# A change to a kernel

A Trainium2 kernel in Tile for eight cores. Each change is traced through the code before it is run; then its result is given, and at the end why.

## The inputs

From the reference program:

~~~python
D_MODEL = 1024
BATCH = 1
SEQ = 512
DEPTH = 2
GRID_W = 64
ROPE_THETA = 10000.0
Q_BLOCK = 128
EPS = 1e-6
N_MIXERS = 2
N_MEM = 256
MEM_HEADS = 4
MEM_HEAD_DIM = 128
MEM_W = MEM_HEADS * MEM_HEAD_DIM
MLA_HEADS = 8
MLA_Q_RANK = 384
MLA_KV_RANK = 256
MLA_NOPE = 128
MLA_ROPE = 64
MLA_V = 128
MLA_IN_W = MLA_Q_RANK + MLA_KV_RANK + MLA_ROPE
GQA_HEADS = 8
GQA_KV_HEADS = 2
GQA_HEAD_DIM = 128
GQA_Q_W = GQA_HEADS * GQA_HEAD_DIM
GQA_KV_W = GQA_KV_HEADS * GQA_HEAD_DIM
GQA_IN_W = GQA_Q_W + 2 * GQA_KV_W
MIX_W = MLA_HEADS * MLA_V + MEM_W
D_FF = -(-8 * D_MODEL // (3 * 256)) * 256
kernel_name = "hybrid_mla_gqa_memory_encoder"
_drawn_inputs = setup_float32
def setup_float32(seed: int = 0) -> dict:
    key = jax.random.key(0)
    ks = iter(jax.random.split(key, 32))
    n_mla = (DEPTH + 1) // 2
    n_gqa = DEPTH // 2
    def w(shape, fan_in):
        return jax.random.normal(next(ks), shape, jnp.float32) * (fan_in ** -0.5)
    def gain(shape):
        return 1.0 + 0.05 * jax.random.normal(next(ks), shape, jnp.float32)
    return {
        "x": jax.random.normal(next(ks), (BATCH, SEQ, D_MODEL), jnp.float32),
        "mem": jax.random.normal(next(ks), (BATCH, N_MEM, D_MODEL), jnp.float32),
        "mem_norm": gain((D_MODEL,)),
        "norm_mix": gain((DEPTH, D_MODEL)),
        "norm_ffn": gain((DEPTH, D_MODEL)),
        "w_out": w((DEPTH, MIX_W, D_MODEL), MIX_W),
        "w_mem_kv": w((DEPTH, D_MODEL, 2 * MEM_W), D_MODEL),
        "memq_norm": gain((DEPTH, MEM_HEAD_DIM)),
        "memk_norm": gain((DEPTH, MEM_HEAD_DIM)),
        "w_gate_up": w((DEPTH, D_MODEL, 2 * D_FF), D_MODEL),
        "w_down": w((DEPTH, D_FF, D_MODEL), D_FF),
        "mla_w_in": w((n_mla, D_MODEL, MLA_IN_W + MEM_W), D_MODEL),
        "mla_q_a_norm": gain((n_mla, MLA_Q_RANK)),
        "mla_w_q_b": w((n_mla, MLA_Q_RANK, MLA_HEADS * (MLA_NOPE + MLA_ROPE)), MLA_Q_RANK),
        "mla_kv_a_norm": gain((n_mla, MLA_KV_RANK)),
        "mla_w_kv_b": w((n_mla, MLA_KV_RANK, MLA_HEADS * (MLA_NOPE + MLA_V)), MLA_KV_RANK),
        "mla_q_norm": gain((n_mla, MLA_NOPE + MLA_ROPE)),
        "mla_k_norm": gain((n_mla, MLA_NOPE + MLA_ROPE)),
        "gqa_w_in": w((n_gqa, D_MODEL, GQA_IN_W + MEM_W), D_MODEL),
        "gqa_q_norm": gain((n_gqa, GQA_HEAD_DIM)),
        "gqa_k_norm": gain((n_gqa, GQA_HEAD_DIM)),
    }
def setup_float32(seed=0):
    import zlib
    import numpy as np
    out = dict(_drawn_inputs(seed))
    spreads = {}
    factors = {'mem_norm': 8.0,
     'norm_mix': 5.588,
     'memq_norm': 8.0,
     'memk_norm': 8.0,
     'mla_q_a_norm': 8.0,
     'mla_kv_a_norm': 8.0,
     'mla_q_norm': 8.0,
     'mla_k_norm': 8.0,
     'gqa_q_norm': 8.0,
     'gqa_k_norm': 8.0}
    for name, (base, spread) in spreads.items():
        noise = np.random.default_rng([zlib.crc32(name.encode()), seed]).standard_normal(out[name].shape)
        drawn = base * np.exp(spread * noise) if base else spread * noise
        out[name] = __import__('jax').numpy.asarray(drawn.astype(out[name].dtype))
    for name, factor in factors.items():
        out[name] = (out[name] * factor).astype(out[name].dtype)
    return out
def setup_inputs():
    return {k: jnp.asarray(v).astype(jnp.bfloat16) for k, v in setup_float32(0).items()}
~~~

## The kernel

This version passes the check below. Parts that the changes do not touch are left out, as marked.

~~~python
import numpy as np
import concourse.bass as bass
from concourse import mybir
from concourse.masks import make_identity
ALL = ("core_a", "core_b", "hbm")
F32 = mybir.dt.float32
F32R = mybir.dt.float32r
F16 = mybir.dt.float16
BF = mybir.dt.bfloat16
I32 = mybir.dt.int32
A = mybir.AluOpType
ACT = mybir.ActivationFunctionType
X = mybir.AxisListType.X
ET = mybir.EngineType
GROUPS = [list(range(8))]
EPS = 1e-6
def input_shard_spec():
    return {
        "x": (None, ALL, None),
        "mla_w_q_b": (None, None, ALL),
        "mla_w_kv_b": (None, None, ALL),
        "w_down": (None, ALL, None),
    }
SHARE = {}
for _tag, _names in {
    "A": "allcq allp0 allp1", "B": "mhl allsa", "Bh": "mg32 allh0 allh1", "C": "kq part0 part1 allsb", "E": "wm0 tab1",
    "F": "memt wm1", "G": "allkv acts0 payk acts1", "H": "sqk sqk1", "I": "sqq allkv1", "J": "xg0 qpt sqq1",
    "K": "allmq allr0 allr1", "N": "xT0 x2_0 x2_1", "O": "x1_0 x1_1", "sqx": "sqx0 sqx1 sq1", "xh": "xh0 xh1 xg1",
    "cat": "cat0 cat1", "rf": "rf0 rf1", "r2": "rd0 rd1", "vf": "vf0 vf1", "ao": "ao0 ao1", "xo": "xo tg fina",
    "xhl": "xhl finb", "tc_": "sqc t1_1", "tm": "tm_a paymq payq1", "tq": "tq t1_0", "allk": "allk allq1", "vt": "vt0 vt1",
    "q1": "t2_0 t2_1", "cg32": "cg32 k1", "x3b": "sqkm x3b",
}.items():
    for _n in _names.split():
        SHARE[_n] = _tag
def _rope_tables(dim):
    pos = np.arange(512)
    row, col = (pos // 64).astype(np.float32), (pos % 64).astype(np.float32)
    ad = dim // 2
    inv = np.float32(10000.0) ** (-np.arange(0, ad, 2, dtype=np.float32) / np.float32(ad))
    ar, ac = row[:, None] * inv, col[:, None] * inv
    c = np.concatenate([np.cos(ar), np.cos(ar), np.cos(ac), np.cos(ac)], 1)
    s = np.concatenate([-np.sin(ar), np.sin(ar), -np.sin(ac), np.sin(ac)], 1)
    return c.T.astype(np.float32), s.T.astype(np.float32)
def _partner(d, w):
    return d ^ w
def kernel(tc, ins, outs):
    nc = tc.nc
    V, S, P, T = nc.vector, nc.scalar, nc.gpsimd, nc.tensor
    pid = nc.sync.partition_id()
    cm, sm = _rope_tables(64)
    cg, sg = _rope_tables(128)
    d_mla = nc.inline_tensor(np.concatenate([cm, sm], 0), name="rope_mla")
    d_gqa = nc.inline_tensor(np.concatenate([cg, sg], 1).astype(np.float16), name="rope_gqa")
    perm = np.zeros((128, 256), np.float16)
# ... lines 55 to 60 left out
    with tc.sbuf_pool(name="w", bufs=1) as wp, tc.sbuf_pool(name="a", bufs=1) as ap, \
         tc.sbuf_pool(name="r", bufs=2) as rp, tc.psum_pool(name="ps", bufs=8) as pp, \
         tc.manual_schedule(engines={ET.PE, ET.Activation, ET.DVE, ET.SP}):
        def psum(dt=F32):
            n = 512 if dt == F32 else 1024
            return pp.tile([128, n], dt, name="ps", tag="ps")
        def sb(shape, dt, name):
            return ap.tile(shape, dt, name=name, tag=SHARE.get(name, name))
        def bc(ap2, n):
            return ap2.unsqueeze(2).to_broadcast([ap2.shape[0], ap2.shape[1], n])
        def mid(ap2, n):
            return ap2.unsqueeze(1).to_broadcast([ap2.shape[0], n, ap2.shape[1]])
        dma = nc.sync.dma_start
        xo = sb([128, 1024], BF, "xo")
        dma(out=xo[0:64, :], in_=ins["x"][0])
        G0 = sb([16, 128], BF, "G0")
        S.dma_start(out=G0[:], in_=ins["norm_mix"].rearrange("l (k p) -> (l k) p", p=128))
        junk = sb([128, 1024], BF, "junk")
        P.memset(junk[:], 0.0)
        G1 = sb([8, 128], BF, "G1")
        G2 = sb([32, 128], BF, "G2")
        V.memset(G1[:], 0.0)
        gcol = {("mix", 0): 40, ("mix", 1): 48}
        fill = {0: 0, 1: 0}
        def grow(eng, g, names, ap_, n, w=128):
            o = fill[g]
            eng(out=(G1, G2)[g][o:o + n, 0:w], in_=ap_)
            fill[g] += n
            for name, c in names:
                gcol[name] = o + c + (32 if g == 0 else 0)
        win0 = wp.tile([128, 8, 1280], BF, name="win0", tag="W2")
        src = ins["mla_w_in"][0].rearrange("(k p) n -> p k n", p=128)
        dma(out=win0[:, :, 0:320], in_=src[:, :, 384:704])
        grow(dma, 0, [("kva", 0)], ins["mla_kv_a_norm"][0].rearrange("(k p) -> k p", p=128), 2)
        grow(S.dma_start, 0, [("qa", 0)], ins["mla_q_a_norm"][0].rearrange("(k p) -> k p", p=128), 3)
        grow(S.dma_start, 0, [("qpe", 0)], ins["mla_q_norm"][:, 128:192], 1, 64)
        grow(S.dma_start, 0, [("kpe", 0)], ins["mla_k_norm"][:, 128:192], 1, 64)
        warm = sb([1, 2], F32, "warm")
        V.memset(warm[:], 0.0)
        S.activation(out=warm[:], in_=warm[:], func=ACT.Exp)
        dma(out=win0[:, :, 384:768], in_=src[:, :, 0:384])
        perms = sb([128, 2, 128], F16, "perms")
        dma(out=perms[:], in_=d_perm[:, :].rearrange("p (a n) -> p a n", a=2))
        tm_o = sb([128, 64], F32, "tm_o")
        dma(out=tm_o[:], in_=d_mla[:, bass.ds(pid * 64, 64)])
        wkv = wp.tile([128, 2, 256], BF, name="wkv")
        dma(out=wkv[:], in_=ins["mla_w_kv_b"][0].rearrange("(k p) n -> p k n", p=128))
        wq = wp.tile([128, 3, 256], BF, name="wq")
        dma(out=wq[:, :, 0:192], in_=ins["mla_w_q_b"][0].rearrange("(k p) n -> p k n", p=128))
        memt = sb([128, 2, 1024], BF, "memt")
        dma(out=memt[:], in_=ins["mem"][0].rearrange("(t p) n -> p t n", p=128))
        grow(dma, 1, [("mem", 0)], ins["mem_norm"].rearrange("(k p) -> k p", p=128), 8)
        grow(dma, 1, [(("ffn", 0), 0), (("ffn", 1), 8)], ins["norm_ffn"].rearrange("l (k p) -> (l k) p", p=128), 16)
        grow(dma, 1, [("memq", 0)], ins["memq_norm"][:, :], 2)
        grow(dma, 1, [("memk", 0)], ins["memk_norm"][:, :], 2)
        grow(dma, 1, [("qn", 0)], ins["mla_q_norm"][:, 0:128], 1)
        grow(dma, 1, [("kn", 0)], ins["mla_k_norm"][:, 0:128], 1)
        grow(dma, 1, [("gq", 0)], ins["gqa_q_norm"][:, :], 1)
        grow(dma, 1, [("gk", 0)], ins["gqa_k_norm"][:, :], 1)
        hm = sb([128, 2], F32, "hm")
        dma(out=hm[:], in_=d_mask[bass.ds(pid, 1), :, :].rearrange("a p o -> (a p) o"))
        tm_a = sb([128, 512], F32, "tm_a")
        dma(out=tm_a[:], in_=d_mla[:, :])
        wm = [sb([128, 8, 2, 128], BF, "wm0"), None]
        mcol = (pid % 4) * 128
        def load_wm(l):
            for i in range(2):
                dma(out=wm[l][:, :, i, :],
                    in_=ins["w_mem_kv"][l].rearrange("(k p) n -> p k n", p=128)[:, :, bass.ds(mcol + i * 512, 128)])
        id32 = sb([128, 128], F32, "id32")
        make_identity(nc, id32[:])
        idb = sb([128, 128], BF, "idb")
        V.tensor_copy(out=idb[:], in_=id32[:])
        idh = sb([128, 128], F16, "idh")
        V.tensor_copy(out=idh[:], in_=id32[:])
        onesb = sb([128, 128], BF, "onesb")
        V.memset(onesb[:], 1.0)
        onesr = sb([128, 128], F32R, "onesr")
        V.tensor_copy(out=onesr[:], in_=onesb[:])
        Mdup = sb([128, 128], F32, "Mdup")
        for a in range(2):
            for b in range(2):
                V.tensor_copy(out=Mdup[a * 64:a * 64 + 64, b * 64:b * 64 + 64], in_=id32[a * 64:a * 64 + 64, a * 64:a * 64 + 64])
        gains = sb([128, 56], F32, "gains")
        def gc(name, n):
            return gains[:, gcol[name]:gcol[name] + n]
        def rsqrt_steps(out, v):
            shp = list(v.shape)
            ti = rp.tile(shp, I32, name="rs_i")
            V.tensor_scalar(out=ti[:], in0=v.bitcast(I32), scalar1=1, scalar2=None, op0=A.logical_shift_right)
            yield
            V.tensor_scalar(out=out.bitcast(I32), in0=ti[:], scalar1=-1, scalar2=0x5F3759DF, op0=A.mult, op1=A.add)
            yield
            t = rp.tile(shp, F32, name="rs_t")
            for _ in range(2):
                V.tensor_mul(out=t[:], in0=out, in1=out)
                yield
                V.scalar_tensor_tensor(out=t[:], in0=t[:], scalar=-0.5, in1=v, op0=A.mult, op1=A.mult)
                yield
                V.scalar_tensor_tensor(out=out, in0=t[:], scalar=1.5, in1=out, op0=A.add, op1=A.mult)
                yield
        def rsqrt(out, v, *between):
            todo = list(between)
            for _ in rsqrt_steps(out, v):
                if todo:
                    todo.pop(0)()
            for f in todo:
                f()
        def warmers(n):
            ps = psum()
            for _ in range(n):
                T.matmul(ps[:], lhsT=junk[:, 0:128], rhs=junk[:, 0:512], start=True, stop=True)
        def collective(n, *dsts):
            return tc.collective(replica_groups=GROUPS, shared_outs=list(dsts), sems=n)
        def send(cc, i, dst, src_, pattern, kind="repeat"):
            inc = cc.remote_dma_broadcast_einops(dst, src_, remote_sem=cc.sems[i], **{kind: pattern})
            cc.wait_inc(cc.sems[i], inc, acquire=[dst])
        def gate(dst, src_):
            dma(out=dst, in_=src_)
        mhl = sb([128, 8, 256], F16, "mhl")
        ssm = sb([128, 2], F32, "ssm")
        mps = []
        def mem_t(mt):
            ps = psum(BF)
            for k in range(8):
                T.transpose(ps[:, k * 128:(k + 1) * 128], memt[:, mt, k * 128:(k + 1) * 128], idb[:])
            mps.append(ps)
        def mem_in(mt, h):
            V.tensor_mul(out=mhl[:, h * 4:h * 4 + 4, mt * 128:mt * 128 + 128], in0=mps[mt][:, h * 512:h * 512 + 512].rearrange("p (k t) -> p k t", k=4),
                         in1=bc(gc("mem", 8)[:, h * 4:h * 4 + 4], 128))
        def mem_ms(mt):
            S.activation(out=junk[:], in_=memt[:, mt, :], func=ACT.Square, accum_out=ssm[:, mt:mt + 1])
        def mem_k(l, ps):
            for k in range(8):
                T.matmul(ps[:, 0:256], lhsT=wm[l][:, k, 0, :], rhs=mhl[:, k, :], start=(k == 0), stop=(k == 7))
        def mem_v(l, ps):
            for mt in range(2):
                for k in range(8):
                    T.matmul(ps[:, 256 + mt * 128:384 + mt * 128], lhsT=mhl[:, k, mt * 128:mt * 128 + 128], rhs=wm[l][:, k, 1, :],
                             start=(k == 0), stop=(k == 7))
        def mem_k_stats(l, ps, misc):
            sqkm = sb([128, 256], F32R, "sqkm")
            S.activation(out=sqkm[:], in_=ps[:, 0:256], func=ACT.Square)
            for mt in range(2):
                T.matmul(misc[:, 256 + mt * 2:258 + mt * 2], lhsT=sqkm[:, mt * 128:mt * 128 + 128], rhs=onesr[:, 0:2], start=True, stop=True)
        def mem_k_chain(m, l, ps, misc, kdt):
# ... lines 207 to 216 left out
            hl = rp.tile([128, 2, 2], BF, name="sprd2")
# ... lines 218 to 222 left out
            rks = rp.tile([128, 256], F32, name="rks", bufs=1)
            S.copy(out=rks[:], in_=rkm)
            yield
            km = m["k"] = sb([128, 256], kdt, f"km{l}")
            V.scalar_tensor_tensor(out=km[:], in0=ps[:, 0:256], scalar=gmem[:, l:l + 1], in1=rks[:], op0=A.mult, op1=A.mult)
        def mem_vs(l, ps, rs):
            vm = sb([128, 2, 128], F16, f"vm{l}")
            for mt in range(2):
                S.mul(out=vm[:, mt], in_=ps[:, 256 + mt * 128:384 + mt * 128], mul=rs[:, 2 + mt:3 + mt])
            return vm
        def spread_mm(hl, n, ps):
            for t in range(n):
                for i in range(2):
                    T.matmul(ps[:, t * 128:(t + 1) * 128], lhsT=hl[:, i, t:t + 1].to_broadcast([128, 128]), rhs=idb[:],
                             start=(i == 0), stop=(i == 1))
            return ps[:, 0:n * 128]
        def spread(cols, n):
            hl = rp.tile([128, 2, n], BF, name=f"sprd{n}")
            V.tensor_copy(out=hl[:, 0], in_=cols)
            V.tensor_sub(out=hl[:, 1], in0=cols, in1=hl[:, 0])
            return spread_mm(hl, n, psum())
        def mem_s(m):
            m["s"] = psum()
            for b in range(2):
                T.matmul(m["s"][:, b * 256:(b + 1) * 256], lhsT=m["q"][:, b * 128:(b + 1) * 128], rhs=m["k"][:], start=True, stop=True)
        def mem_mx(m):
            ps3 = m["s"][:].rearrange("p (b w) -> p b w", b=2)
            mx = m["mx"] = rp.tile([128, 2], F32, name="mxm")
            V.reduce_max(out=mx[:], in_=ps3, axis=X)
            V.tensor_mul(out=mx[:], in0=mx[:], in1=m["sc"][:, 1])
        def mem_ex(m):
            m["sm"] = rp.tile([128, 2], F32, name="smm")
            pe = m["pe"] = rp.tile([128, 512], F16, name="pe")
            for b in range(2):
                S.activation(out=pe[:, b * 256:(b + 1) * 256], in_=m["s"][:, b * 256:(b + 1) * 256], func=ACT.Exp,
                             bias=m["mx"][:, b:b + 1], scale=m["sc"][:, 0, b:b + 1], accum_out=m["sm"][:, b:b + 1])
        def mem_nm(m):
            pe = m["pe"]
            rc = rp.tile([128, 2], F32, name="rcm")
            V.reciprocal(out=rc[:], in_=m["sm"][:])
            pr = rp.tile([128, 512], F16, name="pr")
            for b in range(2):
                V.tensor_scalar(out=pr[:, b * 256:(b + 1) * 256], in0=pe[:, b * 256:(b + 1) * 256], scalar1=rc[:, b:b + 1], scalar2=None, op0=A.mult)
            tp = m["tp"] = psum(F16)
            for j in range(4):
                T.transpose(tp[:, j * 128:(j + 1) * 128], pr[:, j * 128:(j + 1) * 128], idh[:])
        def mem_pc(m):
            pt = m["pt"] = rp.tile([128, 4, 128], F16, name="pt")
            V.tensor_copy(out=pt[:].rearrange("p a b -> p (a b)"), in_=m["tp"][:, 0:512])
        def mem_va(m, ao):
            po = psum()
            for b in range(2):
                for mt in range(2):
                    T.matmul(po[:, b * 128:(b + 1) * 128], lhsT=m["v"][:, mt, :], rhs=m["pt"][:, b * 2 + mt, :], start=(mt == 0), stop=(mt == 1))
            po4 = po[:, 0:256].rearrange("p (s t) -> p s t", s=4)
            S.mul(out=ao[:, 0:4, 1, :], in_=po4, mul=hm[:, 0:1])
            V.tensor_scalar(out=ao[:, 4:8, 1, :], in0=po4, scalar1=hm[:, 1:2], scalar2=None, op0=A.mult)
        warmers(4)
        g0 = psum(BF)
        T.transpose(g0[:, 0:16], G0[:], idb[0:16, 0:16])
        xps = psum(BF)
        for k in range(8):
            T.transpose(xps[:, k * 64:(k + 1) * 64], xo[0:64, k * 128:(k + 1) * 128], idb[0:64, 0:64])
        warmers(3)
        V.tensor_copy(out=gains[:, 40:56], in_=g0[:, 0:16])
        xps3 = xps[:, 0:512].rearrange("p (k t) -> p k t", k=8)
        xg = sb([128, 8, 64], F32, "xg0")
        xhl = sb([128, 2, 8, 64], BF, "xhl")
        for h in (slice(0, 4), slice(4, 8)):
            V.tensor_mul(out=xg[:, h], in0=xps3[:, h], in1=bc(gc(("mix", 0), 8)[:, h], 64))
            S.copy(out=xhl[:, 0, h], in_=xg[:, h])
        for h in (slice(0, 4), slice(4, 8)):
            V.tensor_sub(out=xhl[:, 1, h], in0=xg[:, h], in1=xhl[:, 0, h])
        sqx0 = sb([128, 8, 2, 64], BF, "sqx0")
        for i in range(2):
            S.activation(out=sqx0[:, :, i], in_=xps3, func=ACT.Square)
        xT = sb([128, 8, 64], F32, "xT0")
        for i in range(2):
            S.copy(out=win0[:, :, 320:384].rearrange("p k (b i w) -> p k b i w", b=2, i=2)[:, :, :, i],
                          in_=win0[:, :, 256:320].rearrange("p k (b i w) -> p k b i w", b=2, i=2)[:, :, :, 1 - i])
        def proj0(ps, blk, col):
            for hl in range(2):
                for k in range(8):
                    T.matmul(ps[:, blk * 64:(blk + 1) * 64], lhsT=win0[:, k, col:col + 128], rhs=xhl[:, hl, k, :],
                             start=(k == 0 and hl == 0), stop=(k == 7 and hl == 1))
        sqc = sb([128, 5, 2, 64], F32R, "sqc")
        paykv = sb([128, 2, 64], F16, "paykv")
        payq = sb([128, 3, 64], F16, "payq")
        pay2 = sb([128, 70], F32, "pay2")
        allkv = sb([128, 2, 8, 64], F16, "allkv")
        allcq = sb([128, 3, 8, 64], F16, "allcq")
        allk = sb([128, 8, 70], F32, "allk")
        allmq = sb([128, 8, 64], F32, "allmq")
        cc_ = collective(4, allkv[:], allcq[:], allk[:], allmq[:])
        cc = cc_.__enter__()
        if True:
            pkv = psum()
            for b in range(2):
                proj0(pkv, b, b * 128)
            pkv3 = pkv[:, 0:128].rearrange("p (b t) -> p b t", b=2)
            g1 = psum(BF)
            T.transpose(g1[:, 0:8], G1[:], idb[0:8, 0:8])
            V.tensor_copy(out=gains[:, 32:40], in_=g1[:, 0:8])
            V.tensor_mul(out=paykv[:], in0=pkv3, in1=bc(gc("kva", 2), 64))
            send(cc, 0, allkv[:], paykv[:], "R p j t -> S p j R t")
            for i in range(2):
                S.activation(out=sqc[:, 0:2, i], in_=pkv3, func=ACT.Square)
            gsw_i = sb([128, 4], BF, "gsw_i")
            gsw = sb([128, 4], F32, "gsw")
            def swap_gains(o, name, i):
                gps = psum()
                V.tensor_copy(out=gsw_i[:, o:o + 2], in_=gc(name, 2))
                T.matmul(gps[:, 0:2], lhsT=perms[:, i, :], rhs=gsw_i[:, o:o + 2], start=True, stop=True)
                V.tensor_copy(out=gsw[:, o:o + 2], in_=gps[:, 0:2])
            pk = psum()
            proj0(pk, 0, 256)
            sqp = sb([128, 64], F32R, "sqp")
            S.activation(out=sqp[:], in_=pk[:, 0:64], func=ACT.Square)
            st = psum()
            for k in range(8):
# ... lines 343 to 345 left out
            for j in range(2):
                T.matmul(st[:, 128:130], lhsT=sqc[:, j].rearrange("p a t -> p (a t)"), rhs=onesr[:, 0:2], start=(j == 0), stop=(j == 1))
            swap_gains(0, "qpe", 1)
            T.matmul(st[:, 64:128], lhsT=onesr[:], rhs=sqp[:], start=True, stop=True)
            kt = sb([128, 64], F32, "kt")
            V.scalar_tensor_tensor(out=kt[:], in0=pk[:, 0:64], scalar=gsw[:, 1:2], in1=tm_o[:], op0=A.mult, op1=A.mult)
            pq = psum()
            proj0(pq, 0, 384)
            T.matmul(pk[:, 64:128], lhsT=Mdup[:], rhs=kt[:], start=True, stop=True)
            for b in range(1, 3):
                proj0(pq, b, 384 + b * 128)
            pq3 = pq[:, 0:192].rearrange("p (b t) -> p b t", b=3)
            e2b = sb([128, 64], F32, "e2b")
            V.tensor_scalar(out=e2b[:], in0=st[:, 0:64], scalar1=EPS / 1024, scalar2=EPS * EPS, op0=A.mult, op1=A.add)
            e2 = sb([128, 1], F32, "e2")
            V.tensor_scalar(out=e2[:], in0=st[:, 132:133], scalar1=EPS / 1024, scalar2=EPS * EPS, op0=A.mult, op1=A.add)
            v65 = sb([128, 66], F32, "v65")
            V.scalar_tensor_tensor(out=v65[:, 0:64], in0=st[:, 64:128], scalar=1.0 / 128, in1=e2b[:], op0=A.mult, op1=A.add)
            V.tensor_scalar(out=v65[:, 64:65], in0=st[:, 128:129], scalar1=1.0 / 256, scalar2=e2[:], op0=A.mult, op1=A.add)
            r65 = sb([128, 65], F32, "r65")
            chain = rsqrt_steps(r65[:], v65[:, 0:65])
            for _ in range(4):
                next(chain, None)
            V.tensor_mul(out=payq[:], in0=pq3, in1=bc(gc("qa", 3), 64))
            send(cc, 1, allcq[:], payq[:], "R p j t -> S p j R t")
            for i in range(2):
                S.activation(out=sqc[:, 2:5, i], in_=pq3, func=ACT.Square)
            for j in range(3):
                T.matmul(st[:, 130:132], lhsT=sqc[:, 2 + j].rearrange("p a t -> p (a t)"), rhs=onesr[:, 0:2], start=(j == 0), stop=(j == 2))
            for _ in chain:
                pass
            V.tensor_mul(out=pay2[:, 0:64], in0=pk[:, 64:128], in1=r65[:, 0:64])
            V.tensor_scalar(out=pay2[:, 66:67], in0=v65[:, 64:65], scalar1=EPS, scalar2=None, op0=A.mult)
            V.tensor_copy(out=pay2[:, 67:68], in_=r65[:, 64:65])
            V.tensor_copy(out=pay2[:, 68:70], in_=e2[:].to_broadcast([128, 2]))
            V.tensor_scalar(out=v65[:, 65:66], in0=st[:, 130:131], scalar1=1.0 / 384, scalar2=e2[:], op0=A.mult, op1=A.add)
            V.tensor_scalar(out=pay2[:, 64:66], in0=v65[:, 65:66].to_broadcast([128, 2]), scalar1=EPS, scalar2=None, op0=A.mult)
            send(cc, 2, allk[:], pay2[:], "R p f -> S p R f")
        gate(win0[0:1, 0, 768:769], payq[0:1, 0, 0:1].bitcast(BF))
        dma(out=win0[:, :, 768:1280], in_=src[:, :, 704:1216])
        gate(wm[0][0:1, 0, 0:2, 0], pay2[0:1, 0:2].bitcast(BF)[:, 1::2])
        load_wm(0)
        tg = sb([128, 2, 512], F16, "tg")
        wout = {}
        def load_wout(l, src_):
            wo = wp.tile([128, 12, 1024], BF, name=f"wout{l}", tag="W1")
            so = ins["w_out"][l].rearrange("(k p) n -> p k n", p=128)
            for k in (0, 4, 8):
                gate(wo[0:1, k, 0:1], kT[0:1, 0:1].bitcast(BF)[:, 1::2] if l == 0 and k == 0 else src_[:, 0:1])
                dma(out=wo[:, k:k + 4, :], in_=so[:, k:k + 4, :])
                if l == 0 and k == 0:
                    yield
            wout[l] = wo
            yield
        def load_gu(l, src_):
            wg = wp.tile([128, 8, 2, 352], BF, name=f"wgu{l}")
            sg_ = ins["w_gate_up"][l].rearrange("(k p) n -> p k n", p=128)
            gate(wg[0:1, 0, 0:2, 0], src_[:, 0:2])
            for h in range(2):
                dma(out=wg[:, :, h, :], in_=sg_[:, :, bass.ds(pid * 352 + h * 2816, 352)])
            return wg
        def load_dn(l, src_):
            wd = wp.tile([128, 3, 1024], BF, name=f"wdn{l}")
            gate(wd[0:1, 0:3:2, 0], src_[:, 0:2])
            dma(out=wd[:, 0:2, :], in_=ins["w_down"][l, 0:256].rearrange("(k p) n -> p k n", p=128))
            dma(out=wd[0:96, 2, :], in_=ins["w_down"][l, 256:352])
            return wd
        g2 = psum(BF)
        T.transpose(g2[:, 0:32], G2[:], idb[0:32, 0:32])
        V.tensor_copy(out=gains[:, 0:32], in_=g2[:, 0:32])
        swap_gains(2, "gq", 0)
        gnope = sb([128, 1], F32, "gnope")
        V.tensor_mul(out=gnope[:], in0=gc("qn", 1), in1=gc("kn", 1))
        for i in range(2):
            S.copy(out=wq[:, :, 192:256].rearrange("p k (b i w) -> p k b i w", b=2, i=2)[:, :, :, i],
                   in_=wq[:, :, 128:192].rearrange("p k (b i w) -> p k b i w", b=2, i=2)[:, :, :, 1 - i])
        S.copy(out=xT[:], in_=xps3)
        gmem = sb([128, 2], F32, "gmem")
        V.tensor_mul(out=gmem[:], in0=gc("memq", 2), in1=gc("memk", 2))
        tq = sb([128, 512], F32, "tq")
        S.mul(out=tq[:], in_=tm_a[:], mul=gsw[:, 0:1])
        def wide(ps, w, nj, c, src_):
            for j in range(nj):
                T.matmul(ps[:], lhsT=w[:, j, c:c + 128], rhs=src_[:, j], start=(j == 0), stop=(j == nj - 1))
        def stats(ps, srcs):
            n = len(srcs)
            for t in range(4):
                for i, s_ in enumerate(srcs):
                    o = (t * n + i) * 2
                    T.matmul(ps[:, o:o + 2], lhsT=s_[:, t * 128:(t + 1) * 128], rhs=onesr[:, 0:2], start=True, stop=True)
            return ps[:, 0:8 * n].rearrange("p (t i two) -> p t i two", t=4, i=n)[:, :, :, 0]
        def scales(r, n, name, d):
            sc = sb([128, 2, n], F32, name)
            for i, sgn in enumerate((1.0, -1.0)):
                V.tensor_scalar(out=sc[:, i], in0=r, scalar1=sgn * d ** -0.5, scalar2=None, op0=A.mult)
            return sc
        def mem_q_proj0():
            pm = mem0["pm"] = psum()
            for b in range(4):
                proj0(pm, b, 768 + b * 128)
        def mem_q_send0():
            paymq = sb([128, 8, 64], F32, "paymq")
            pm4 = mem0["pm"][:, 0:256].rearrange("p (h t) -> p h t", h=4)
            S.mul(out=paymq[:, 0:4], in_=pm4, mul=hm[:, 0:1])
            V.tensor_scalar(out=paymq[:, 4:8], in0=pm4, scalar1=hm[:, 1:2], scalar2=None, op0=A.mult)
            send(cc, 3, allmq[:], paymq[:], "R p S t -> S p R t", "rearrange")
            cc_.__exit__(None, None, None)
        mem0 = {}
        for t in range(2):
            mem_t(t)
        for t in range(2):
            for h in range(2):
                mem_in(t, h)
        pkn, pvv, pqn, pqp = psum(), psum(), psum(), psum()
        wide(pkn, wkv, 2, 0, allkv)
        sqk = sb([128, 512], F32R, "sqk")
        S.activation(out=sqk[:], in_=pkn[:], func=ACT.Square)
        for t in range(4):
            for j in range(2):
                T.matmul(pvv[:, t * 128:(t + 1) * 128], lhsT=allkv[:, j, 2 * t:2 * t + 2].rearrange("p r t -> p (r t)"),
                         rhs=wkv[:, j, 128:256], start=(j == 0), stop=(j == 1))
        wide(pqn, wq, 3, 0, allcq)
        sqq = sb([128, 2, 512], F32R, "sqq")
        S.activation(out=sqq[:, 0], in_=pqn[:], func=ACT.Square)
        wide(pqp, wq, 3, 128, allcq)
        S.activation(out=sqq[:, 1], in_=pqp[:], func=ACT.Square)
        qpt = sb([128, 512], F32, "qpt")
        V.tensor_mul(out=qpt[:], in0=pqp[:], in1=tq[:])
        kq = sb([128, 4, 512], F32R, "kq")
        kT, qT, qpT, kpT = (kq[:, i, :] for i in range(4))
        S.copy(out=qT, in_=pqn[:])
        est = sb([128, 4, 6], F32, "est")
        for h in range(2):
            V.tensor_copy(out=est[h * 64:h * 64 + 64], in_=allk[h * 64:h * 64 + 64, h::2, 64:70])
        V.tensor_copy(out=kpT.rearrange("p (r t) -> p r t", r=8), in_=allk[:, :, 0:64])
        sps = stats(psum(), [sqq[:, 0], sqq[:, 1], sqk[:]])
        kg = rp.tile([128, 512], F32, name="gn")
        S.mul(out=kg[:], in_=pkn[:], mul=gnope[:])
        vt0 = sb([128, 4, 128], F16, "vt0")
        for t in range(4):
            S.mul(out=vt0[:, t, :], in_=pvv[:, t * 128:(t + 1) * 128], mul=est[:, t, 3:4])
        for t in range(2):
            mem_ms(t)
        vst = sb([128, 4, 3], F32, "vst")
        V.scalar_tensor_tensor(out=vst[:], in0=sps, scalar=1.0 / 128, in1=est[:, :, 0:3], op0=A.mult, op1=A.add)
        r3 = sb([128, 4, 3], F32, "r3")
        rsqrt(r3[:].rearrange("p a b -> p (a b)"), vst[:].rearrange("p a b -> p (a b)"))
        rr = sb([128, 8], F32, "rr")
        V.tensor_copy(out=rr[:, 0:4], in_=r3[:, :, 2])
        V.tensor_mul(out=rr[:, 4:8], in0=r3[:, :, 0], in1=r3[:, :, 1])
        rkp = spread(rr[:, 0:4], 4)
        V.tensor_mul(out=rr[:, 4:8], in0=rr[:, 4:8], in1=vst[:, :, 0])
        mem_q_proj0()
        rhp = spread(rr[:, 4:8], 4)
        V.tensor_mul(out=kT, in0=kg[:], in1=rkp)
        for t in range(4):
            V.tensor_mul(out=qpT[:, t * 128:(t + 1) * 128], in0=qpt[:, t * 128:(t + 1) * 128], in1=rhp[:, t * 128:(t + 1) * 128])
            if t == 0:
                scq = scales(r3[:, :, 0], 4, "scq", 192)
        mem_q_send0()
        wl = load_wout(0, allmq[0:1, 0, :].bitcast(BF)[:, 1::2])
        next(wl)
        def mem_q_v(v, ps2, e_ap):
            V.tensor_scalar(out=v, in0=e_ap[:, 0:2], scalar1=hm[:, 0:1], scalar2=None, op0=A.mult)
            V.scalar_tensor_tensor(out=v, in0=e_ap[:, 2:4], scalar=hm[:, 1:2], in1=v, op0=A.mult, op1=A.add)
            yield
            V.scalar_tensor_tensor(out=v, in0=ps2, scalar=1.0 / 128, in1=v, op0=A.mult, op1=A.add)
            yield
        def mem_q0():
            mem0["q"] = sb([128, 256], F32R, "qm0")
            V.tensor_add(out=mem0["q"][:].rearrange("p (r t) -> p r t", r=4), in0=allmq[:, 0:4], in1=allmq[:, 4:8])
            sqm = sb([128, 256], F32R, "sqm")
            S.activation(out=sqm[:], in_=mem0["q"][:], func=ACT.Square)
            for b in range(2):
                T.matmul(mem0["m"][:, 320 + b * 2:322 + b * 2], lhsT=sqm[:, b * 128:(b + 1) * 128], rhs=onesr[:, 0:2], start=True, stop=True)
        def mem_q0_chain():
            v = sb([128, 2], F32, "vmq")
            yield from mem_q_v(v[:], mem0["m"][:, 320:324].rearrange("p (b two) -> p b two", two=2)[:, :, 0], est[:, :, 4])
            r = sb([128, 2], F32, "rmq")
            yield from rsqrt_steps(r[:], v[:])
            mem0["sc"] = scales(r[:], 2, "scm0", 128)
        def mem_k0():
            mem0["ps"] = psum()
            mem_k(0, mem0["ps"])
            mem0["m"] = psum()
            mem_k_stats(0, mem0["ps"], mem0["m"])
        class Head:
            def __init__(self, l, scores, vt, sc):
                self.ao = sb([128, 8, 2, 64], F16, f"ao{l}")
                self.scores, self.vt, self.sc, self.po = scores, vt, sc, None
                self.ps, self.nb, self.pe, self.sm, self.tp, self.pt = ({} for _ in range(6))
            def s(self, t):
                self.ps[t] = psum()
                self.scores(t, self.ps[t])
            def mx(self, t):
                mx = rp.tile([128, 1], F32, name="mx", bufs=4)
                V.reduce_max(out=mx[:], in_=self.ps[t][:], axis=X)
                nb = self.nb[t] = rp.tile([128, 1], F32, name="nb", bufs=4)
                V.tensor_mul(out=nb[:], in0=mx[:], in1=self.sc[:, 1, t:t + 1])
            def ex(self, t):
                sm_ = self.sm[t] = rp.tile([128, 1], F32, name="sm", bufs=4)
                pe = self.pe[t] = rp.tile([128, 512], F16, name="pe")
                S.activation(out=pe[:], in_=self.ps[t][:], func=ACT.Exp, bias=self.nb[t][:], scale=self.sc[:, 0, t:t + 1], accum_out=sm_[:])
            def nm(self, t):
                rc = rp.tile([128, 1], F32, name="rc", bufs=4)
                V.reciprocal(out=rc[:], in_=self.sm[t][:])
                pr = rp.tile([128, 512], F16, name="pr")
                V.tensor_scalar(out=pr[:], in0=self.pe[t][:], scalar1=rc[:], scalar2=None, op0=A.mult)
                tp = self.tp[t] = psum(F16)
                for j in range(4):
                    T.transpose(tp[:, j * 128:(j + 1) * 128], pr[:, j * 128:(j + 1) * 128], idh[:])
            def pc(self, t, eng):
                pt = self.pt[t] = rp.tile([128, 4, 128], F16, name="pt")
                eng(out=pt[:].rearrange("p a b -> p (a b)"), in_=self.tp[t][:, 0:512])
            def va(self, t):
                if self.po is None:
                    self.po = psum()
                for j in range(4):
                    T.matmul(self.po[:, t * 128:(t + 1) * 128], lhsT=self.vt[:, j, :], rhs=self.pt[t][:, j, :], start=(j == 0), stop=(j == 3))
            def out(self, h):
                eng = (S.copy, V.tensor_copy)[h]
                eng(out=self.ao[:, h * 4:h * 4 + 4, 0], in_=self.po[:, h * 256:h * 256 + 256].rearrange("p (s t) -> p s t", s=4))
        def step(g, n=1):
            for _ in range(n):
                next(g, None)
        def scores0(t, ps):
            T.matmul(ps[:], lhsT=qpT[:, t * 128:(t + 1) * 128], rhs=kpT, start=True, stop=False)
            T.matmul(ps[:], lhsT=qT[:, t * 128:(t + 1) * 128], rhs=kT, start=False, stop=True)
        def post(l, ao, xT, wo, wgu, wdn, finish, after_r, after_p):
# ... lines 575 to 584 left out
            with collective(4, cat[:], allh[:], allr[:]) as cc:
# ... lines 586 to 589 left out
                for c in range(2):
# ... lines 591 to 595 left out
                    V.tensor_add(out=x1[:, sl], in0=xT[:, sl], in1=po[c][:, 0:256].rearrange("p (k t) -> p k t", k=4))
                    V.tensor_mul(out=xh[:, sl], in0=x1[:, sl], in1=bc(gc(g, 8)[:, sl], 64))
                    send(cc, 1 + c, allh[:, c].rearrange("p r k t -> p r (k t)"), xh[:, sl].rearrange("p k t -> p (k t)"), "R p f -> S p R f")
                    S.activation(out=sqx[:, sl], in_=x1[:, sl], func=ACT.Square)
                for k in range(8):
                    T.matmul(sp[:, 0:64], lhsT=onesb[:], rhs=sqx[:, k, :], start=(k == 0), stop=(k == 7))
# ... lines 602 to 609 left out
            for fs in ((0, 1), (2,)):
# ... lines 611 to 618 left out
                for f in fs:
                    m = 128 if f < 2 else 96
                    gn = rp.tile([128, 512], F32, name="gn")
                    V.tensor_mul(out=gn[0:m, :], in0=pgu[f, 0][0:m, :], in1=allr_[0:m, :])
                    th = rp.tile([128, 512], F32, name="th", bufs=1)
                    S.activation(out=th[0:m, :], in_=gn[0:m, :], func=ACT.Tanh, scale=0.5)
                    V.scalar_tensor_tensor(out=gn[0:m, :], in0=th[0:m, :], scalar=1.0, in1=gn[0:m, :], op0=A.add, op1=A.mult)
                    V.tensor_mul(out=acts[0:m, f, :], in0=gn[0:m, :], in1=pgu[f, 1][0:m, :])
# ... lines 627 to 629 left out
            with collective(2, allp[:]) as cc:
# ... lines 631 to 643 left out
                for c in range(2):
                    ps = psum()
                    for r_ in range(8):
                        T.matmul(ps[:, 0:256], lhsT=idb[:], rhs=allp[:, c, r_].rearrange("p f t -> p (f t)"), start=(r_ == 0), stop=(r_ == 7))
                    sl = slice(c * 4, c * 4 + 4)
                    tmp = rp.tile([128, 4, 64], F32, name="tmp", bufs=1)
# ... lines 650 to 669 left out
        hd.nm(2)
        kc = mem_k_chain(mem0, 0, mem0["ps"], mem0["m"], F32R)
        step(kc, 4)
        hd.pc(2, V.tensor_copy)
# ... lines 674 to 676 left out
        hd.va(2)
        mem_v(0, mem0["ps"])
        step(kc, 2)
        mem_q0()
# ... lines 681 to 688 left out
        step(qc, 20)
        mem0["v"] = mem_vs(0, mem0["ps"], mem0["r"])
        hd.out(0)
        hd.out(1)
        mem_s(mem0)
        mem_mx(mem0)
        mem_ex(mem0)
        mem_nm(mem0)
        mem_pc(mem0)
        ao0 = hd.ao
        mem_va(mem0, ao0)
        next(wl)
        wo0 = wout[0]
# ... lines 702 to 707 left out
        def finish0(c, sl, x1, tmp, x2):
            V.tensor_add(out=x2[:, sl], in0=x1[:, sl], in1=tmp[:])
            V.tensor_mul(out=xg1[:, sl], in0=x2[:, sl], in1=bc(gc(("mix", 1), 8)[:, sl], 64))
            for i in range(2):
                S.activation(out=sq1[:, sl, i], in_=x2[:, sl], func=ACT.Square)
            if c == 0:
                hold["w"] = [psum(), psum(), psum()]
# ... lines 715 to 720 left out
        win1 = wp.tile([128, 8, 2048], BF, name="win1", tag="W2")
        s1 = ins["gqa_w_in"][0].rearrange("(k p) n -> p k n", p=128)
        def load_late(allr):
            gate(win1[0:1, 0:8:2, 0], allr[:, 0:4])
            for k in range(0, 8, 2):
                dma(out=win1[:, k:k + 2, :], in_=s1[:, k:k + 2, :])
            gate(tg[0:1, 0, 0:1], allr[:, 0:1].bitcast(F16))
            dma(out=tg[:], in_=d_gqa[:, :].rearrange("p (a n) -> p a n", a=2))
        tab1 = sb([128, 4, 512], F16, "tab1")
        def load_wm1(a_):
            wm[1] = sb([128, 8, 2, 128], BF, "wm1")
            gate(wm[1][0:1, 0, 0:2, 0], a_[:, 0:2])
            load_wm(1)
            for i, (j, col) in enumerate(((0, gc("gq", 1)), (1, gsw[:, 2:3]), (0, gc("gk", 1)), (1, gsw[:, 3:4]))):
                S.mul(out=tab1[:, i], in_=tg[:, j], mul=col)
        x2 = post(0, ao0, xT, wo0, gu0, dn0, finish0, load_late, load_wm1)
# ... lines 737 to 775 left out
        sqq1 = sb([128, 512], F32R, "sqq1")
        S.activation(out=sqk1[:], in_=kraw, func=ACT.Square)
        S.activation(out=sqq1[:], in_=qraw, func=ACT.Square)
        pps = [psum(), psum()]
        T.matmul(pps[0][:], lhsT=perms[:, 0, :], rhs=kraw, start=True, stop=True)
# ... lines 781 to 786 left out
        def rope1(i, n):
            raw = (kraw, qraw)[i]
            if n == 0:
                V.tensor_mul(out=t1[i][:], in0=raw, in1=tab1[:, 2 - 2 * i])
            elif n == 1:
                V.tensor_mul(out=t2[i][:], in0=pps[i][:], in1=tab1[:, 3 - 2 * i])
            else:
                V.tensor_add(out=t1[i][:], in0=t1[i][:], in1=t2[i][:])
# ... lines 795 to 798 left out
        V.tensor_add(out=mem1["q"][:].rearrange("p (r t) -> p r t", r=4), in0=allq1[:, 1, 0:4], in1=allq1[:, 1, 4:8])
        sqm1 = sb([128, 256], F32R, "sqm")
        S.activation(out=sqm1[:], in_=mem1["q"][:], func=ACT.Square)
        for h in range(2):
            V.tensor_copy(out=est1[h * 64:h * 64 + 64], in_=alls1[h * 64:h * 64 + 64, h::2, :])
# ... lines 804 to 810 left out
        V.scalar_tensor_tensor(out=vst1, in0=s4, scalar=1.0 / 128, in1=est1[:, :, 0:1].to_broadcast([128, 4, 2]), op0=A.mult, op1=A.add)
# ... lines 812 to 819 left out
        V.tensor_mul(out=k1[:], in0=t1[0][:], in1=rk1)
# ... lines 821 to 823 left out
        def scores1(t, ps):
            T.matmul(ps[:], lhsT=t1[1][:, t * 128:(t + 1) * 128], rhs=k1[:], start=True, stop=True)
# ... lines 826 to 859 left out
        def finish1(c, sl, x1, tmp, x2):
            V.tensor_add(out=x3b[:, sl], in0=x1[:, sl], in1=tmp[:])
        post(1, ao1, x2, wo1, gu1, dn1, finish1, lambda a_: None, lambda a_: None)
        alls = [sb([64, 8, 512], BF, f"alls{c}") for c in "ab"]
        with collective(2, alls[0][:], alls[1][:]) as cc:
            for c in range(2):
                fin = sb([64, 512], BF, f"fin{'ab'[c]}")
                ps = psum(BF)
                for k in range(4):
                    T.transpose(ps[0:64, k * 128:(k + 1) * 128], x3b[:, c * 4 + k, :], idb[:])
                V.tensor_copy(out=fin[:], in_=ps[0:64, 0:512])
                send(cc, c, alls[c][:], fin[:], "R p f -> S p R f")
                dma(out=outs[0][0, :, c * 512:(c + 1) * 512].rearrange("(r t) n -> t r n", t=64), in_=alls[c][:])
~~~

## The check

Each version is built for the chip and then run in the instruction-level simulator with its race detector on. The run must end, and the outputs must be finite and agree with the reference within bounds. A version can fail by a data race, a semaphore race, a deadlock, NaN or inf, wrong values, a read of memory that it has not written, or a refusal by the build. The simulator fills memory that was never written with NaN and refuses most reads of bytes that still belong to an earlier tile. Tile gives a tile its slot at its first write; tiles of one tag take their slots in the order in which the code first writes them, while other ready work may be reordered; a deadlock over slots is found when the kernel is built.

## Change 1, to the kernel above

~~~diff
--- before.py
+++ after.py
@@ -75,12 +75,15 @@
         dma(out=xo[0:64, :], in_=ins["x"][0])
         G0 = sb([16, 128], BF, "G0")
         S.dma_start(out=G0[:], in_=ins["norm_mix"].rearrange("l (k p) -> (l k) p", p=128))
+        warm = sb([1, 2], F32, "warm")
+        V.memset(warm[:], 0.0)
+        S.activation(out=warm[:], in_=warm[:], func=ACT.Exp)
         junk = sb([128, 1024], BF, "junk")
-        P.memset(junk[:], 0.0)
-        G1 = sb([8, 128], BF, "G1")
-        G2 = sb([32, 128], BF, "G2")
+        V.memset(junk[:, 0:512], 0.0)
+        G1 = sb([16, 128], BF, "G1")
+        G2 = sb([24, 128], BF, "G2")
         V.memset(G1[:], 0.0)
-        gcol = {("mix", 0): 40, ("mix", 1): 48}
+        gcol = {("mix", 0): 48, ("mix", 1): 56}
         fill = {0: 0, 1: 0}
         def grow(eng, g, names, ap_, n, w=128):
             o = fill[g]
@@ -95,9 +98,7 @@
         grow(S.dma_start, 0, [("qa", 0)], ins["mla_q_a_norm"][0].rearrange("(k p) -> k p", p=128), 3)
         grow(S.dma_start, 0, [("qpe", 0)], ins["mla_q_norm"][:, 128:192], 1, 64)
         grow(S.dma_start, 0, [("kpe", 0)], ins["mla_k_norm"][:, 128:192], 1, 64)
-        warm = sb([1, 2], F32, "warm")
-        V.memset(warm[:], 0.0)
-        S.activation(out=warm[:], in_=warm[:], func=ACT.Exp)
+        grow(S.dma_start, 0, [("mem", 0)], ins["mem_norm"].rearrange("(k p) -> k p", p=128), 8)
         dma(out=win0[:, :, 384:768], in_=src[:, :, 0:384])
         perms = sb([128, 2, 128], F16, "perms")
         dma(out=perms[:], in_=d_perm[:, :].rearrange("p (a n) -> p a n", a=2))
@@ -109,7 +110,8 @@
         dma(out=wq[:, :, 0:192], in_=ins["mla_w_q_b"][0].rearrange("(k p) n -> p k n", p=128))
         memt = sb([128, 2, 1024], BF, "memt")
         dma(out=memt[:], in_=ins["mem"][0].rearrange("(t p) n -> p t n", p=128))
-        grow(dma, 1, [("mem", 0)], ins["mem_norm"].rearrange("(k p) -> k p", p=128), 8)
+        tm_a = sb([128, 512], F32, "tm_a")
+        dma(out=tm_a[:], in_=d_mla[:, :])
         grow(dma, 1, [(("ffn", 0), 0), (("ffn", 1), 8)], ins["norm_ffn"].rearrange("l (k p) -> (l k) p", p=128), 16)
         grow(dma, 1, [("memq", 0)], ins["memq_norm"][:, :], 2)
         grow(dma, 1, [("memk", 0)], ins["memk_norm"][:, :], 2)
@@ -119,8 +121,6 @@
         grow(dma, 1, [("gk", 0)], ins["gqa_k_norm"][:, :], 1)
         hm = sb([128, 2], F32, "hm")
         dma(out=hm[:], in_=d_mask[bass.ds(pid, 1), :, :].rearrange("a p o -> (a p) o"))
-        tm_a = sb([128, 512], F32, "tm_a")
-        dma(out=tm_a[:], in_=d_mla[:, :])
         wm = [sb([128, 8, 2, 128], BF, "wm0"), None]
         mcol = (pid % 4) * 128
         def load_wm(l):
@@ -141,7 +141,7 @@
         for a in range(2):
             for b in range(2):
                 V.tensor_copy(out=Mdup[a * 64:a * 64 + 64, b * 64:b * 64 + 64], in_=id32[a * 64:a * 64 + 64, a * 64:a * 64 + 64])
-        gains = sb([128, 56], F32, "gains")
+        gains = sb([128, 64], F32, "gains")
         def gc(name, n):
             return gains[:, gcol[name]:gcol[name] + n]
         def rsqrt_steps(out, v):
@@ -284,7 +284,7 @@
         for k in range(8):
             T.transpose(xps[:, k * 64:(k + 1) * 64], xo[0:64, k * 128:(k + 1) * 128], idb[0:64, 0:64])
         warmers(3)
-        V.tensor_copy(out=gains[:, 40:56], in_=g0[:, 0:16])
+        V.tensor_copy(out=gains[:, 48:64], in_=g0[:, 0:16])
         xps3 = xps[:, 0:512].rearrange("p (k t) -> p k t", k=8)
         xg = sb([128, 8, 64], F32, "xg0")
         xhl = sb([128, 2, 8, 64], BF, "xhl")
@@ -300,6 +300,9 @@
         for i in range(2):
             S.copy(out=win0[:, :, 320:384].rearrange("p k (b i w) -> p k b i w", b=2, i=2)[:, :, :, i],
                           in_=win0[:, :, 256:320].rearrange("p k (b i w) -> p k b i w", b=2, i=2)[:, :, :, 1 - i])
+        def wide(ps, w, nj, c, src_):
+            for j in range(nj):
+                T.matmul(ps[:], lhsT=w[:, j, c:c + 128], rhs=src_[:, j], start=(j == 0), stop=(j == nj - 1))
         def proj0(ps, blk, col):
             for hl in range(2):
                 for k in range(8):
@@ -321,8 +324,8 @@
                 proj0(pkv, b, b * 128)
             pkv3 = pkv[:, 0:128].rearrange("p (b t) -> p b t", b=2)
             g1 = psum(BF)
-            T.transpose(g1[:, 0:8], G1[:], idb[0:8, 0:8])
-            V.tensor_copy(out=gains[:, 32:40], in_=g1[:, 0:8])
+            T.transpose(g1[:, 0:16], G1[:], idb[0:16, 0:16])
+            V.tensor_copy(out=gains[:, 32:48], in_=g1[:, 0:16])
             V.tensor_mul(out=paykv[:], in0=pkv3, in1=bc(gc("kva", 2), 64))
             send(cc, 0, allkv[:], paykv[:], "R p j t -> S p j R t")
             for i in range(2):
@@ -370,6 +373,10 @@
             send(cc, 1, allcq[:], payq[:], "R p j t -> S p j R t")
             for i in range(2):
                 S.activation(out=sqc[:, 2:5, i], in_=pq3, func=ACT.Square)
+            for t in range(2):
+                mem_t(t)
+            pkn = psum()
+            wide(pkn, wkv, 2, 0, allkv)
             for j in range(3):
                 T.matmul(st[:, 130:132], lhsT=sqc[:, 2 + j].rearrange("p a t -> p (a t)"), rhs=onesr[:, 0:2], start=(j == 0), stop=(j == 2))
             for _ in chain:
@@ -381,7 +388,7 @@
             V.tensor_scalar(out=v65[:, 65:66], in0=st[:, 130:131], scalar1=1.0 / 384, scalar2=e2[:], op0=A.mult, op1=A.add)
             V.tensor_scalar(out=pay2[:, 64:66], in0=v65[:, 65:66].to_broadcast([128, 2]), scalar1=EPS, scalar2=None, op0=A.mult)
             send(cc, 2, allk[:], pay2[:], "R p f -> S p R f")
-        gate(win0[0:1, 0, 768:769], payq[0:1, 0, 0:1].bitcast(BF))
+        gate(win0[0:1, 0, 768:769], e2[0:1, 0:1].bitcast(BF)[:, 1:2])
         dma(out=win0[:, :, 768:1280], in_=src[:, :, 704:1216])
         gate(wm[0][0:1, 0, 0:2, 0], pay2[0:1, 0:2].bitcast(BF)[:, 1::2])
         load_wm(0)
@@ -410,23 +417,12 @@
             dma(out=wd[:, 0:2, :], in_=ins["w_down"][l, 0:256].rearrange("(k p) n -> p k n", p=128))
             dma(out=wd[0:96, 2, :], in_=ins["w_down"][l, 256:352])
             return wd
-        g2 = psum(BF)
-        T.transpose(g2[:, 0:32], G2[:], idb[0:32, 0:32])
-        V.tensor_copy(out=gains[:, 0:32], in_=g2[:, 0:32])
-        swap_gains(2, "gq", 0)
-        gnope = sb([128, 1], F32, "gnope")
-        V.tensor_mul(out=gnope[:], in0=gc("qn", 1), in1=gc("kn", 1))
         for i in range(2):
             S.copy(out=wq[:, :, 192:256].rearrange("p k (b i w) -> p k b i w", b=2, i=2)[:, :, :, i],
                    in_=wq[:, :, 128:192].rearrange("p k (b i w) -> p k b i w", b=2, i=2)[:, :, :, 1 - i])
         S.copy(out=xT[:], in_=xps3)
-        gmem = sb([128, 2], F32, "gmem")
-        V.tensor_mul(out=gmem[:], in0=gc("memq", 2), in1=gc("memk", 2))
         tq = sb([128, 512], F32, "tq")
         S.mul(out=tq[:], in_=tm_a[:], mul=gsw[:, 0:1])
-        def wide(ps, w, nj, c, src_):
-            for j in range(nj):
-                T.matmul(ps[:], lhsT=w[:, j, c:c + 128], rhs=src_[:, j], start=(j == 0), stop=(j == nj - 1))
         def stats(ps, srcs):
             n = len(srcs)
             for t in range(4):
@@ -439,10 +435,11 @@
             for i, sgn in enumerate((1.0, -1.0)):
                 V.tensor_scalar(out=sc[:, i], in0=r, scalar1=sgn * d ** -0.5, scalar2=None, op0=A.mult)
             return sc
-        def mem_q_proj0():
-            pm = mem0["pm"] = psum()
-            for b in range(4):
-                proj0(pm, b, 768 + b * 128)
+        def mem_q_proj0(bs):
+            if "pm" not in mem0:
+                mem0["pm"] = psum()
+            for b in bs:
+                proj0(mem0["pm"], b, 768 + b * 128)
         def mem_q_send0():
             paymq = sb([128, 8, 64], F32, "paymq")
             pm4 = mem0["pm"][:, 0:256].rearrange("p (h t) -> p h t", h=4)
@@ -451,22 +448,23 @@
             send(cc, 3, allmq[:], paymq[:], "R p S t -> S p R t", "rearrange")
             cc_.__exit__(None, None, None)
         mem0 = {}
-        for t in range(2):
-            mem_t(t)
+        pqn, pqp, pvv = psum(), psum(), psum()
+        sqk = sb([128, 512], F32R, "sqk")
+        S.activation(out=sqk[:], in_=pkn[:], func=ACT.Square)
+        wide(pqn, wq, 3, 0, allcq)
+        sqq = sb([128, 2, 512], F32R, "sqq")
+        S.activation(out=sqq[:, 0], in_=pqn[:], func=ACT.Square)
+        g2 = psum(BF)
+        T.transpose(g2[:, 0:24], G2[:], idb[0:24, 0:24])
+        V.tensor_copy(out=gains[:, 0:24], in_=g2[:, 0:24])
+        swap_gains(2, "gq", 0)
+        gnope = sb([128, 1], F32, "gnope")
+        V.tensor_mul(out=gnope[:], in0=gc("qn", 1), in1=gc("kn", 1))
+        gmem = sb([128, 2], F32, "gmem")
+        V.tensor_mul(out=gmem[:], in0=gc("memq", 2), in1=gc("memk", 2))
         for t in range(2):
             for h in range(2):
                 mem_in(t, h)
-        pkn, pvv, pqn, pqp = psum(), psum(), psum(), psum()
-        wide(pkn, wkv, 2, 0, allkv)
-        sqk = sb([128, 512], F32R, "sqk")
-        S.activation(out=sqk[:], in_=pkn[:], func=ACT.Square)
-        for t in range(4):
-            for j in range(2):
-                T.matmul(pvv[:, t * 128:(t + 1) * 128], lhsT=allkv[:, j, 2 * t:2 * t + 2].rearrange("p r t -> p (r t)"),
-                         rhs=wkv[:, j, 128:256], start=(j == 0), stop=(j == 1))
-        wide(pqn, wq, 3, 0, allcq)
-        sqq = sb([128, 2, 512], F32R, "sqq")
-        S.activation(out=sqq[:, 0], in_=pqn[:], func=ACT.Square)
         wide(pqp, wq, 3, 128, allcq)
         S.activation(out=sqq[:, 1], in_=pqp[:], func=ACT.Square)
         qpt = sb([128, 512], F32, "qpt")
@@ -479,6 +477,10 @@
             V.tensor_copy(out=est[h * 64:h * 64 + 64], in_=allk[h * 64:h * 64 + 64, h::2, 64:70])
         V.tensor_copy(out=kpT.rearrange("p (r t) -> p r t", r=8), in_=allk[:, :, 0:64])
         sps = stats(psum(), [sqq[:, 0], sqq[:, 1], sqk[:]])
+        for t in range(4):
+            for j in range(2):
+                T.matmul(pvv[:, t * 128:(t + 1) * 128], lhsT=allkv[:, j, 2 * t:2 * t + 2].rearrange("p r t -> p (r t)"),
+                         rhs=wkv[:, j, 128:256], start=(j == 0), stop=(j == 1))
         kg = rp.tile([128, 512], F32, name="gn")
         S.mul(out=kg[:], in_=pkn[:], mul=gnope[:])
         vt0 = sb([128, 4, 128], F16, "vt0")
@@ -493,10 +495,11 @@
         rr = sb([128, 8], F32, "rr")
         V.tensor_copy(out=rr[:, 0:4], in_=r3[:, :, 2])
         V.tensor_mul(out=rr[:, 4:8], in0=r3[:, :, 0], in1=r3[:, :, 1])
+        mem_q_proj0(range(2))
         rkp = spread(rr[:, 0:4], 4)
         V.tensor_mul(out=rr[:, 4:8], in0=rr[:, 4:8], in1=vst[:, :, 0])
-        mem_q_proj0()
         rhp = spread(rr[:, 4:8], 4)
+        mem_q_proj0(range(2, 4))
         V.tensor_mul(out=kT, in0=kg[:], in1=rkp)
         for t in range(4):
             V.tensor_mul(out=qpT[:, t * 128:(t + 1) * 128], in0=qpt[:, t * 128:(t + 1) * 128], in1=rhp[:, t * 128:(t + 1) * 128])
~~~

### Trace

1. The hunks in the diff's order.
 - `warm` moves ahead of `junk`. `junk` is zeroed by `V` over columns 0:512 only. `G1` becomes 16 rows, `G2` 24, and the mix columns move to 48 and 56.
 - The `mem` gain rows go to `G1` through `S.dma_start`. The `tm_a` load moves up the SP queue.
 - `gains` grows from 56 to 64 columns, with the g0 copy to 48:64 and the g1 copy to 32:48.
 - `wide` is defined earlier. Both `mem_t` calls and `wide(pkn, ...)` move up inside the collective, between the `sqc[:, 2:5]` squares and the `st[:, 130:132]` matmuls.
 - The gate on `win0` now reads `e2`.
 - The g2 block (`gnope`, `gmem`, second `swap_gains`) moves after `sqq[:, 0]`. The `pvv` matmuls move after `stats`. `mem_q_proj0` runs in two halves around the spreads.

2. Gain bookkeeping. In group 0, `fill` runs kva 0:2, qa 2:5, qpe 5, kpe 6, mem 7:15, which is 15 rows of 16. Row 15 keeps the zero from `V.memset(G1[:], 0.0)`, while qpe and kpe fill only 64 columns over the same zeros. With the offset 32, kva is at 32, qa 34, qpe 37, kpe 38 and mem 39:47, all inside the copied 32:48. `gc("qpe", 2)` is 37:39, so qpe and kpe are still neighbours.
 Group 1 runs ffn 0:16, memq 16:18, memk 18:20, qn 20, kn 21, gq 22, gk 23, exactly 24 rows. `G2` has no memset, but every row is loaded. `gc("gq", 2)` is 22:24. Columns 24:32 of `gains` are never written, and no printed name maps there. Mix occupies 48:64. The counts agree.

3. Is any gain read before its new writer? `mem_in` reads 39:47, written by the g1 copy inside the collective, earlier in DVE order. `gnope` and `gmem` read 16:22 after the moved g2 copy. The first reader of `gnope` is `S.mul(out=kg[:], ...)`, later in the text. `gsw[:, 2:4]` is read by `tab1`, much later. The transposes use `idb[0:16, 0:16]` and `idb[0:24, 0:24]`, which match the row counts and start at partition 0.

4. Does the half memset of `junk` leave a NaN read? `warmers` reads `junk[:, 0:128]` and `junk[:, 0:512]`, all zeroed. `mem_ms` only writes `junk[:]`. Columns 512:1024 have no printed reader before that write. `V` may write SBUF, and Tile orders it before the PE reads.

5. The gate: `e2[0:1, 0:1].bitcast(BF)[:, 1:2]` is one 2-byte element, the high half of the fp32 value, into the one element `win0[0:1, 0, 768:769]`. `e2` is written once by `V.tensor_scalar` before this point, and the later accesses are reads. The following DMA overwrites columns 768:1280 of `win0`, with the write-after-write tracked by Tile. The value is finite and then replaced.

6. PSUM slots, 8 of them. On a free-pool reading, at the first write of `pkn` the tiles with reads still to come are `xps` (until `S.copy(out=xT[:], in_=xps3)`), `pk`, `st`, `pq` at worst, `mps[0]`, `mps[1]` and `pkn`: 7. `pkv` was last read by the `sqc[:, 0:2]` squares.
 As a stricter test, suppose slots rotate. First writes are warm 0, g0 1, xps 2, warm 3, pkv 4, g1 5, pk 6, st 7, gps 8, pq 9, mps0 10, mps1 11, pkn 12 (pk, st and gps may permute with the omitted lines 343 to 345). Then mps0 needs the slot of `xps`, freed by `S.copy(xT)`. Does ACT reach that copy while PE waits? Between `sqc[:, 2:5]` and it, ACT has only the `wq` copies, which need a DMA issued long before. So ACT gets there and PE resumes; no cycle even then.

7. Later slots. `pqn`, `g2`, gps, `pqp`, the stats tile, `pvv`, `pm` and two spreads follow as 13 to 21. `pvv` (18) reuses mps0 and `pm` (19) mps1, both last read by `mem_in`. DVE reaches `mem_in` after the g2 copy and `swap_gains`, whose PE work precedes `pqp`. Spread 20 reuses `pkn`, freed by `S.mul(kg)`, which needs only `gnope`. Spread 21 reuses `pqn`, freed by `S.copy(out=qT, ...)`. By live count, at the second spread: pm, rkp, rhp, plus possibly pkn, pqn and pvv, 6 at worst, and the last three drain on ACT without new PE work.

8. Can `wide(pkn, wkv, 2, 0, allkv)` inside the collective block the cores on each other? Its data comes from `send(cc, 0, allkv[:], paykv[:], ...)`, with `acquire=[dst]` on `cc.sems[0]`. Every core issues send 0 from `paykv`, which needs `pkv` and g1, all before the wait. Send 1 depends on `payq`, also earlier in text. Send 2 needs `st[:, 130:132]`, behind the wait on PE, but no core needs send 2 to produce send 0. The graph between cores is acyclic. Each send keeps its own semaphore index and no increment is added. The earlier text read `allkv` before `cc_.__exit__` as well, and the output loop likewise reads `alls[0]` before its second send.

9. Does inserting PE work disturb an accumulation group? The Trainium skill's PSUM page says a starting matmul clears written-bits over its whole bank and quadrants. The inserted work writes other tiles, hence other banks, and the `st` group of three remains contiguous with start on j = 0. In `pm`, each `proj0` block completes its 16 matmuls before the next starts, and the spreads between blocks 1 and 2 use their own banks. Blocks 0 and 1 keep their data, since clearing touches bits only. `pm` is read only in `mem_q_send0`, after both halves, and blocks 0 to 3 are all covered by `range(2)` and `range(2, 4)`.

10. Shared tags and names. `tm_a` is still first of "tm" before `paymq`; `sqq` still precedes `allkv1`; `sqk` precedes `sqk1`; `mhl` precedes `allsa`. `memt` is loaded by SP before any gated DMA, so `mem_t` inside the collective has its source, and `mem_ms` still reads it before `wm1`. `allkv` is read by the later `pvv` matmuls before `acts0` takes "G". `mem0` is bound before `mem_q_proj0` is called, and `mps` and `mem_t` are defined above.

11. Space: `gains` grows 32 bytes per partition; `G1` and `G2` keep 256-byte rows. The total cannot be formed from the printed lines. The insides of `mem_k_chain`, `post` and `finish0` are partly omitted; nothing printed makes them depend on a renamed column.

12. Weighing: no certain fault was found. The riskiest new access is the read of `allkv` on PE before send 2; it is closed by `cc.wait_inc(cc.sems[i], inc, acquire=[dst])` recorded at send 0, with `paykv` independent of anything later. Next is PSUM pressure from `mem_t` while `xps` is live, closed by the independent `S.copy(out=xT[:], in_=xps3)`. The forecast is a pass.

Verdict before the run: it passes the check (chance of passing: 88 in 100).

### Result

The version passed the check.

## Why change 1 passed

A near version produced NaN or inf:

~~~text
concourse.bass_interp.WorkerFailure: Worker process crashed during simulation: 1 (exit code 1), 3 (exit code 1), 4 (exit code 1), 5 (exit code 1), 6 (exit code 1), 7 (exit code 1), 8 (exit code 1)
Worker 1 raised bass_rust.NonfiniteError: ps_433 has 1024 nan elements, 25%
(The other workers' errors are in this exception's `raised`, and on stderr.)
~~~

From that version to this one:

~~~diff
--- before.py
+++ after.py
@@ -82,5 +82,5 @@
         V.memset(junk[:, 0:512], 0.0)
         G1 = sb([16, 128], BF, "G1")
-        G2 = sb([32, 128], BF, "G2")
+        G2 = sb([24, 128], BF, "G2")
         V.memset(G1[:], 0.0)
         gcol = {("mix", 0): 48, ("mix", 1): 56}
@@ -456,6 +456,6 @@
         S.activation(out=sqq[:, 0], in_=pqn[:], func=ACT.Square)
         g2 = psum(BF)
-        T.transpose(g2[:, 0:32], G2[:], idb[0:32, 0:32])
-        V.tensor_copy(out=gains[:, 0:32], in_=g2[:, 0:32])
+        T.transpose(g2[:, 0:24], G2[:], idb[0:24, 0:24])
+        V.tensor_copy(out=gains[:, 0:24], in_=g2[:, 0:24])
         swap_gains(2, "gq", 0)
         gnope = sb([128, 1], F32, "gnope")
~~~

The `mem` rows left group 1, so its `grow` calls now fill 16 + 2 + 2 + 1 + 1 + 1 + 1 = 24 rows. `G2` has no memset; only those DMAs write it. The change holds because the shape and the reads shrink together: `G2 = sb([24, 128], BF, "G2")`, `T.transpose(g2[:, 0:24], G2[:], idb[0:24, 0:24])` and the copy of `g2[:, 0:24]`.

The near version kept 32 rows and transposed all of them, so rows 24 to 31 were read unwritten, as NaN. A PE transpose puts each input row in one output column on all 128 partitions: 8 columns × 128 partitions = 1024 elements, exactly the message's `ps_433 has 1024 nan elements, 25%`, and 8 of 32 columns is 25%. The message does not say which tile `ps_433` is; the count makes `g2` the likely one. The differing lines are only these three.

In the kernel before the change, the 8 `mem` rows filled group 1 to 32, so the full transpose read written rows. `G1` is different: 15 of 16 rows are loaded, and `V.memset(G1[:], 0.0)` covers row 15 and the half rows of `qpe` and `kpe`. The deciding rule, NaN in memory never written, is the checker's, stated with the kernel.

The trace in hindsight. The forecast was right. Step 2 decided it: `G2` "has no memset, but every row is loaded", with 24 rows counted and the transpose matched in step 3. The closing step nevertheless ranked `allkv` and PSUM pressure as riskiest, although the near version broke at `G2`. Recounts agree: 15 rows of `G1`, `mem` at 39:47, `gc("gq", 2)` at 22:24, six slots at worst at the second spread. Step 6's order of first writes rested in part on omitted lines 343 to 345, as it said. The pass settles its doubts about slots and the early `wide(pkn, wkv, 2, 0, allkv)` for the build and simulator only; a chip was not run.

To carry over. When rows move out of a gathered tile that has no memset, recount the rows its loads fill and check that the tile's shape, the transpose's input and identity, and the copy's range all shrink to that count.
